# A change to a kernel

A Trainium2 kernel in raw Bass. Each change is traced through the code before it is run; then its result is given, and at the end why.

## The inputs

From the reference program:

~~~python
D_MODEL = 1024
BATCH = 1
SEQ = 256
DEPTH = 2
CHUNK = 64
PE_DIM = 256
EPS = 1e-6
M_HEADS = 4
M_DK = 256
M_DV = 256
M_QK = M_HEADS * M_DK
M_V = M_HEADS * M_DV
CONV_K = 4
R_HEADS = 4
R_DK = 256
R_DV = 512
R_QK = R_HEADS * R_DK
R_V = R_HEADS * R_DV
ROPE_BASE = 10000.0
D_FF = 4 * D_MODEL
IN_SIZES = (M_QK, M_QK, M_V, M_V, M_HEADS, M_HEADS, R_QK, R_QK, R_V, R_V, D_MODEL, D_MODEL)
N_IN = M_QK * 2 + M_V * 2 + M_HEADS * 2 + R_QK * 2 + R_V * 2 + D_MODEL * 2
F_GATE_OFFSET = M_QK * 2 + M_V * 2 + M_HEADS
GLA_HEADS = 4
GLA_VW = D_MODEL // 2
GLA_DV = GLA_VW // GLA_HEADS
GLA_KW = GLA_VW // 2
GLA_DK = GLA_KW // GLA_HEADS
GLA_LORA = 16
GLA_TAU = 16.0
GLA_CHUNK = 64
RWKV_W = D_MODEL - GLA_VW
RWKV_HEAD = 64
RWKV_HEADS = RWKV_W // RWKV_HEAD
RWKV_W_LORA = 32
RWKV_A_LORA = 32
RWKV_G_LORA = 96
RWKV_LNX_EPS = 64e-5
ATT_HEADS = 8
ATT_HEAD = D_MODEL // ATT_HEADS
IDX_HEADS = 8
IDX_DIM = 64
TOPK_MAX = 256
Q_BLOCK = 128
ROPE_THETA = 10000.0
NEG = -1e30
def setup_inputs(seed=0):
    out = dict(first_inputs(seed))
    for name, value in second_inputs(seed + 1).items():
        if name != "x":
            out[name + "_2"] = value
    return out
def setup_inputs(seed=0):
    import zlib
    import numpy as np
    out = dict(_drawn_inputs(seed))
    spreads = {}
    factors = {'conv_b': 5.812,
     'norm3_g': 3.933,
     'gla_a_b_2': 4.439,
     'gla_norm_g_2': 4.668,
     'rwkv_w2_2': 8.0,
     'rwkv_a0_2': 3.334,
     'rwkv_lnx_g_2': 2.856,
     'rwkv_lnx_b_2': 5.013}
    for name, (base, spread) in spreads.items():
        noise = np.random.default_rng([zlib.crc32(name.encode()), seed]).standard_normal(out[name].shape)
        drawn = base * np.exp(spread * noise) if base else spread * noise
        out[name] = __import__('jax').numpy.asarray(drawn.astype(out[name].dtype))
    for name, factor in factors.items():
        out[name] = (out[name] * factor).astype(out[name].dtype)
    return out
~~~

## The kernel

This version passes the check below. Parts that the changes do not touch are left out, as marked.

~~~python
from contextlib import ExitStack
import numpy as np
import concourse.bass as bass
from concourse import mybir
F32 = mybir.dt.float32
F32R = mybir.dt.float32r
U32 = mybir.dt.uint32
ALU = mybir.AluOpType
ACT = mybir.ActivationFunctionType
AXX = mybir.AxisListType.X
P = 128
D = 1024
S = 256
TT = S // P
# ... lines 15 to 20 left out
SPLIT = 2
EPS = 1e-6
HEADS = 4
# ... lines 24 to 29 left out
CHUNK, TILE = {}, {}
# ... lines 31 to 33 left out
        CHUNK[_name, _i] = _c
        TILE[_name, _i] = _t
# ... lines 36 to 54 left out
COL = {}
# ... lines 56 to 58 left out
    COL[_name] = _c
    _c += _n
COLS_A = _c
# ... lines 62 to 92 left out
KEYS, PH, PK = 128, 8, 16
JH = KEYS // 2
PAIRS = JH // 2
GT = 4
HOT = 3
# ... lines 98 to 158 left out
    _counts[_by] += 1
    LO_COUNT[_t] = (_by, _counts[_by])
LORA = 1024
G2, W2 = (slice(0, 96), slice(0, EW)), (slice(96, 128), slice(0, EW))
GA2, A2 = (slice(0, 32), slice(EW, EW + 256)), (slice(32, 64), slice(EW, 2 * EW))
EROW = {"gla_g": slice(0, GDV), "lnx_g": slice(GDV, GDV + EW), "lnx_b": slice(GDV + EW, GDV + 2 * EW)}
EROWS = GDV + 2 * EW
HALVES = tuple(slice(t * P, (t + 1) * P) for t in range(TT))
# ... lines 167 to 177 stand in the diff
EVEN_ACT = steps("side", "gates", "lnexp", "w", "a", "decays", "keys", "copied", "std")
EVEN_DVE = steps("side", "la", "cumsum", "decayed", "scores", "states", "gla")
CHUNKS = TT * CH
LEVEL_STEPS = [f"{s}{n}" for n in range(LEVELS) for s in "xd"]
RW_PE = steps("bonus", "norm", "nat", "lr", "x0", *LEVEL_STEPS[2:], "z", "y")
RW_ACT = steps("decays", "norm", "nat", "z", "std")
RW_DVE = steps("cumsum", "bonus", "norm", "tilde", "lr", *LEVEL_STEPS, "stats")
ODD_PE = steps("it", "index0", "index1", "qt0", "qt1", "L00", "L10", "qt2", "qt3", "L01", "L11", "T00", "T01", "T10", "T11",
# ... lines 186 to 189 left out
class Order:
    def __init__(self, eng, own):
        self.eng, self.own, self.count = eng, own, {}
    def __call__(self, ins, signal=None):
        s = self.own if signal is None else signal
        self.count[s] = self.count.get(s, 0) + 1
        ins.then_inc(s, 1)
        self.eng.wait_ge(s, self.count[s])
    def also(self, ins):
        self.count[self.own] = self.count.get(self.own, 0) + 1
        ins.then_inc(self.own, 1)
# ... lines 201 to 205 left out
class Common:
    def __init__(self, nc, ctx, weights):
# ... lines 208 to 212 left out
        self.raw = sb("raw", [P, RAW, TW])
        self.w_hi = sb("w_hi", [P, SPLIT, TW], F32R)
        self.w_lo = sb("w_lo", [P, SPLIT, TW], F32R)
        self.x = sb("x", [P, TT, D])
        self.act_hi = sb("act_hi", [P, KD, S], F32R)
        self.act_lo = sb("act_lo", [P, KD, S], F32R)
        self.ident_sb = sb("ident_sb", [P, P])
        self.ident = self.ident_sb[:, :]
        self.psum = [ctx.enter_context(nc.psum_tensor(f"bank{b}", [P, CW], F32)) for b in range(8)]
        self.raw_loaded = [sem(f"raw_loaded{r}") for r in range(RAW)]
        self.hi_ready = sem("hi_ready")
        self.lo_ready = sem("lo_ready")
# ... lines 225 to 227 left out
def first_block(nc, ctx, m, x_in, rows, cols, bgate, p_t, w_pe, final_row, identity, consts_a):
    raw, w_hi, w_lo, x, act_hi, act_lo, ident, psum = m.raw, m.w_hi, m.w_lo, m.x, m.act_hi, m.act_lo, m.ident, m.psum
    raw_loaded, hi_ready, lo_ready, tile_used, x_ready = m.raw_loaded, m.hi_ready, m.lo_ready, m.tile_used, m.x_ready
# ... lines 231 to 236 left out
    def cst(name):
        first, n = CONST_A[name]
        return const_a[:, first:first + n]
# ... lines 240 to 242 left out
    qk_t = sb("qk_t", [P, 16, S], F32, attention)
# ... lines 244 to 252 left out
    col = sb("col", [P, COLS_A], F32, memory)
    bgate_row = sb("bgate_row", [P, 8], F32, memory)
    shifted = sb("shifted", [P, 4, S + 3], F32, memory)
    conv = sb("conv", [P, 4, S], F32, memory)
# ... lines 257 to 262 left out
    gz = sb("gz", [P, TT, 8], F32, memory)
    gl = sb("gl", [P, 4, TT, HEADS], F32, memory)
# ... lines 265 to 291 left out
    read_act = sem("read_act")
# ... lines 293 to 297 left out
    xn_ready = sem("xn_ready")
    trans_done = sem("trans_done")
    t_hi = sem("t_hi")
    t_lo = sem("t_lo")
    gw_split = sem("gw_split")
    gate_mm = sem("gate_mm")
    gz_ready = sem("gz_ready")
    lnf_ready = sem("lnf_ready")
    lf_ready = sem("lf_ready")
    gi_ready = sem("gi_ready")
    m_ready = sem("m_ready")
    fm_ready = sem("fm_ready")
    mmask_ready = sem("mmask_ready")
    decay_ready = sem("decay_ready")
    floor_ready = sem("floor_ready")
    tap_ready = sem("tap_ready")
    conv_done = sem("conv_done")
    mqk_ready = sem("mqk_ready")
    rqk_ready = sem("rqk_ready")
    score_done = sem("score_done")
    weighed_ready = sem("weighed_ready")
    y_done = sem("y_done")
# ... lines 320 to 324 left out
    y_ready = sem("y_ready")
    merged_ready = sem("merged_ready")
    sq_ready = sem("sq_ready")
    ff_hi = sem("ff_hi")
    ff_lo = sem("ff_lo")
    pe_mm = sem("pe_mm")
    def wait_read(eng, c, layer):
        by_act, count = TAKEN[c]
        if by_act:
            eng.wait_ge(read_act, count + layer * A_LAYER["read_act"])
        else:
            eng.wait_ge(read_dve, count + layer * A_LAYER["read_dve"])
    with nc.Block() as block:
# ... lines 338 to 347 left out
        def _(pool):
            pool.dma_start(ident, identity).then_inc(ident_loaded, 16)
            for layer in range(LAYERS):
                if layer:
                    pool.wait_ge(t_lo, layer * A_LAYER["t_lo"])
                pool.dma_start(col[:, :], cols[layer]).then_inc(col_loaded, 16)
                pool.dma_start(bgate_row[:, :], bgate[layer].partition_broadcast(P)).then_inc(col_loaded, 16)
                if layer == 0:
                    pool.dma_start(const_a[:, :], consts_a).then_inc(const_loaded, 16)
                for r in range(ROWS_A):
                    if layer and r < RROW:
                        wait_read(pool, ROW_CHUNK[ROWS_A - RROW + r], layer - 1)
                    if r >= RROW:
                        if r - RROW in GAIN_ROWS:
                            pool.wait_ge(y_ready, GAIN_ROWS[r - RROW] + layer * A_LAYER["y_ready"])
                        else:
                            wait_read(pool, ROW_CHUNK[r - RROW], layer)
                    if r == ROW_OF["ffb2", 0]:
                        pool.wait_ge(t_lo, T_MG + layer * A_LAYER["t_lo"])
# ... lines 367 to 376 left out
        def _(pe):
# ... lines 378 to 381 left out
            def natural(base, k0, c, per, hi, lo, ready, tiles, half):
                for j in range(per) if tiles is None else tiles:
# ... lines 384 to 386 left out
                    for kk, t in [(n, t) for t in range(TT) for n in range(KB)] if apart else [(n, t) for n in range(KB) for t in range(TT)]:
# ... lines 388 to 392 left out
                        last = mm3(psum[2 * (c % 2) + t][:, :], hi[:, ki, ts], lo[:, ki, ts], w_hi[:, k % SPLIT, ws],
                                   w_lo[:, k % SPLIT, ws], ki == 0, ki == per * KB - 1)
# ... lines 395 to 397 left out
            def featured(base, k0, c, hi, lo, ready):
                for j in range(2):
                    k = k0 + j
                    pe.wait_ge(lo_ready, base + (k + 1))
                    for kk, f in [(kk, f) for f in range(4) for kk in range(KB)] if ready is None else [(kk, f) for kk in range(KB) for f in range(4)]:
# ... lines 403 to 407 left out
                        wh, wl = w_hi[:, k % SPLIT, ws], w_lo[:, k % SPLIT, ws]
# ... lines 409 to 412 left out
            def transposes(src, blocks, first=0):
                for b in range(first // 2, (first + blocks) // 2):
# ... lines 415 to 418 left out
                    last.then_inc(trans_done, 1)
            pe.wait_ge(ident_loaded, 16)
            for layer in range(LAYERS):
# ... lines 422 to 425 left out
                def nat(name, i, hi, lo, ready=None, tiles=None, half=None):
                    if tiles is None or 0 in tiles:
                        bank_free(CHUNK[name, i])
                    natural(base, TILE[name, i], CHUNK[name, i], PER_CHUNK[name], hi, lo, ready, tiles, half)
                def feat(name, i, hi, lo, ready=None):
                    bank_free(CHUNK[name, i])
                    featured(base, TILE[name, i], CHUNK[name, i], hi, lo, ready)
                def by_bank(first):
                    def wait(j, kk):
                        if kk % 2 == 0:
                            pe.wait_ge(t_lo, first + (j * KB + kk) // 2 + 1 + layer * A_LAYER["t_lo"])
                    return wait
                def normed(i):
                    for t in range(TT):
                        pe.wait_ge(xn_ready, TT * i + t + 1 + layer * A_LAYER["xn_ready"])
                        for k in range(KD):
                            last = nc.tensor.transpose(psum[4 + k // 2][:, (k % 2) * S + t * P:(k % 2) * S + (t + 1) * P],
                                                       gate[:, t, k * P:(k + 1) * P], ident)
                            if t == TT - 1 and k % 2:
                                last.then_inc(trans_done, 1)
                normed(0)
                def input_gates(j, kk):
                    by_bank(T_H)(j, kk)
                    if j == 0 or kk < KB - 1:
                        return
                    pe.wait_ge(gw_split, 2 + layer * A_LAYER["gw_split"])
                    for t in range(TT):
                        for k in range(KD):
                            ts = slice(t * P, (t + 1) * P)
                            last = mm3(psum[6][:, t * 8:t * 8 + 8], act_hi[:, k, ts], act_lo[:, k, ts], gw_hi[:, k, :],
# ... lines 456 to 461 stand in the diff
                lf = gl[:, 2, :, :]
# ... lines 463 to 474 stand in the diff
                                               ident[0:HEADS, 0:HEADS])
                last.then_inc(gate_mm, 1)
                for h in range(HEADS):
# ... lines 478 to 484 stand in the diff
                    def outputs(h):
                        pe.wait_ge(weighed_ready, h0 + h + 1 + layer * A_LAYER["weighed_ready"])
                        if h >= 1:
                            pe.wait_ge(y_read, HEADS * layer + h)
                        if h == 0:
                            wait_read(pe, v_chunk, layer)
                        w = weighed[:, h % 2, :]
                        nc.tensor.matmul(psum[6][:, 0:width], w[:, 0:P], values(0, h), start=True, stop=True)
                        nc.tensor.matmul(psum[7][:, 0:width], w[:, P:2 * P], values(0, h), start=True, stop=False)
                        nc.tensor.matmul(psum[7][:, 0:width], w[:, 2 * P:3 * P], values(1, h), start=False, stop=True).then_inc(y_done, 1)
                    def scores(h):
                        if h >= 2:
                            pe.wait_ge(weighed_ready, h0 + h - 1 + layer * A_LAYER["weighed_ready"])
                        bank = psum[4 + h % 2]
                        for d in range(2):
                            nc.tensor.matmul(bank[:, 0:S], qk_t[:, 8 + 2 * h + d, 0:P], qk_t[:, 2 * h + d, :], start=d == 0, stop=d == 1)
                        for d in range(2):
                            last = nc.tensor.matmul(bank[:, S:S + P], qk_t[:, 8 + 2 * h + d, P:S], qk_t[:, 2 * h + d, P:S],
# ... lines 503 to 518 left out
                attend(0, MDV + 1, lambda t, h: val_m[:, t, h, :], mqk_ready, CHUNK["mv", 1], my_read,
                       lambda i, j: nat("mo", i, act_hi, act_lo, tiles=(j,)))
                nat("gm", 0, act_hi, act_lo)
                nat("gm", 1, act_hi, act_lo, tiles=(0,))
                pe.wait_ge(y_ready, 2 + layer * A_LAYER["y_ready"])
                transposes(lambda k, t: y[:, t, k * P:(k + 1) * P], KD)
                nat("gm", 1, act_hi, act_lo, tiles=(1,))
                nat("bm", 0, mix_hi, mix_lo, by_bank(T_YM))
                nat("bm", 1, mix_hi, mix_lo)
                for i in range(4):
                    feat("rqk", i, act_hi, act_lo)
                for i in range(4):
                    nat("rv", i, act_hi, act_lo)
                attend(HEADS, RDV, lambda t, h: val_r[:, t, h * RDV:(h + 1) * RDV], rqk_ready, CHUNK["rv", 3], ry_read,
                       lambda i, j: nat("rg", i, act_hi, act_lo, tiles=(j,)))
                for i in range(2, 4):
                    nat("rg", i, act_hi, act_lo)
                nat("gr", 0, act_hi, act_lo)
                pe.wait_ge(y_ready, 6 + layer * A_LAYER["y_ready"])
                transposes(lambda k, t: y[:, t, k * P:(k + 1) * P], KD)
                nat("gr", 1, act_hi, act_lo)
                pe.wait_ge(t_lo, T_YR + 4 + layer * A_LAYER["t_lo"])
# ... lines 541 to 552 left out
                for half, (one, two) in enumerate((("ffa1", "ffa2"), ("ffb1", "ffb2"))):
                    for i in range(4):
                        feat(one, i, act_hi, act_lo, by_bank(T_H2) if half == 0 and i == 0 else None)
                    def up_half(j, kk):
                        if kk == 0:
                            pe.wait_ge(ff_lo, 4 * half + j + 1 + layer * A_LAYER["ff_lo"])
# ... lines 559 to 561 left out
                nat("peg", 0, act_hi, act_lo, by_bank(T_H3))
# ... lines 563 to 569 left out
                nat("peg", 1, act_hi, act_lo, half=half_done)
        @block.scalar
        def _(act):
            def split_hi(base, k, free=True):
                act.wait_ge(raw_loaded[k % RAW], base * (16 // RAW) + 16 * (k // RAW + 1))
                if free:
                    act.wait_ge(tile_used, base + (k - 1))
                nc.scalar.activation(w_hi[:, k % SPLIT, :], raw[:, k % RAW, :], ACT.Copy).then_inc(hi_ready, 1)
            do = Order(act, act_step)
            def mean_square(n):
# ... lines 580 to 586 left out
                do(nc.scalar.activation(front_eps[:, :], front[:, :], ACT.Identity, bias=eps, scale=1.0 / D))
                do(nc.scalar.activation(spare[:, :], eps, ACT.Sqrt))
                for t in range(TT):
# ... lines 590 to 592 left out
                    do(nc.scalar.activation(rstd[:, t:t + 1], ssq[:, t:t + 1], ACT.Sqrt, bias=front_eps[:, t:t + 1], scale=1.0 / D), std_ready)
            for layer in range(LAYERS):
                base = layer * TILES_A
                def stream(name, i, left=0):
                    for j in range(PER_CHUNK[name] - left):
                        split_hi(base, TILE[name, i] + j + SPLIT)
                def taken(name, i):
                    act.wait_ge(tile_used, base + (TILE[name, i] + PER_CHUNK[name]))
                def norm(i):
                    mean_square(3 * layer + i)
                    if i == 0 and layer == 0:
                        split_hi(0, 0, free=False)
                    if i == 0:
                        act.wait_ge(col_loaded, layer * 32 + 32)
                        do(nc.scalar.activation(gw_hi[:, :, :].rearrange("p k n -> p (k n)"), col[:, COL["gatew"]:COL["gatew"] + 64], ACT.Copy), gw_split)
                    g0 = COL[f"norm{i + 1}"]
                    first = (T_H, T_H2, T_H3)[i]
                    for b in range(KD // 2):
                        act.wait_ge(trans_done, first + b + 1 + layer * A_LAYER["trans_done"])
                        for k in (2 * b, 2 * b + 1):
                            ins = nc.scalar.activation(act_hi[:, k, :], psum[4 + b][:, (k % 2) * S:(k % 2 + 1) * S], ACT.Copy,
                                                       scale=col[:, g0 + k:g0 + k + 1])
                            do(ins, t_hi if k % 2 else None)
                def mixed(first, k0, banks=range(KD // 2)):
                    for b in banks:
                        act.wait_ge(trans_done, first + b + 1 + layer * A_LAYER["trans_done"])
                        do(nc.scalar.activation(mix_hi[:, k0 + 2 * b:k0 + 2 * b + 2, :].rearrange("p k s -> p (k s)"),
                                                psum[4 + b][:, :], ACT.Copy), t_hi)
                norm(0)
# ... lines 622 to 659 stand in the diff
                    do(nc.scalar.activation(hstd[:, :, :], stats[:, :, :, 1], ACT.Sqrt, bias=eps), hstd_ready)
                def gates(name, i, func, dst, src=None):
                    stream(name, i)
                    wait_read(act, CHUNK[name, i], layer)
                    do(nc.scalar.activation(dst, pre[:, :, :] if src is None else src, func), gated)
                for i in range(2):
                    held = merged[:, :, i * CW:(i + 1) * CW]
                    gates("mo", i, ACT.Sigmoid, held, held)
# ... lines 668 to 673 left out
                for i in range(4):
# ... lines 675 to 677 left out
                    biased("rqk", i, COL["brqk"])
                for i in range(4):
                    stream("rv", i)
                def r_outputs(h):
                    act.wait_ge(y_done, HEADS + h + 1 + layer * A_LAYER["y_done"])
                    for t in range(TT):
                        do(nc.scalar.activation(y[:, t, h * RDV:(h + 1) * RDV], psum[6 + t][:, :], ACT.Copy), ry_read if t == 1 else None)
                def held_gate(i):
                    wait_read(act, CHUNK["rg", i], layer)
                    held = gate[:, :, i * CW:(i + 1) * CW]
                    do(nc.scalar.activation(held, held, ACT.Silu), gated)
                first_tile = TILE["rg", 0]
                split_hi(base, first_tile + SPLIT)
                r_outputs(0)
                split_hi(base, first_tile + 1 + SPLIT)
                r_outputs(1)
                held_gate(0)
                split_hi(base, first_tile + 2 + SPLIT)
                r_outputs(2)
                split_hi(base, first_tile + 3 + SPLIT)
# ... lines 698 to 700 left out
                for i in range(2, 4):
                    gates("rg", i, ACT.Silu, pre[:, :, :])
# ... lines 703 to 707 left out
                stream("br", 1, left=1)
                mixed(T_MG, 0, (0, 1))
                split_hi(base, TILE["out", 0] + 1)
                mixed(T_MG, 0, (2, 3))
                stream("out", 0)
                stream("out", 1, left=1)
                norm(1)
                split_hi(base, TILE["ffa1", 0] + 1)
                for half, (one, two) in enumerate((("ffa1", "ffa2"), ("ffb1", "ffb2"))):
                    for i in range(4):
                        stream(one, i)
                        taken(one, i)
                        if 4 * half + i >= 1:
                            act.wait_ge(ff_lo, 4 * half + i + layer * A_LAYER["ff_lo"])
                        for f in range(4):
                            n = COL["bff1"] + 16 * half + 4 * i + f
                            do(nc.scalar.activation(conv[:, f, :], psum[2 * (CHUNK[one, i] % 2) + f // 2][:, (f % 2) * S:(f % 2 + 1) * S],
                                                    ACT.Relu, bias=col[:, n:n + 1]), read_act if f == 3 else None)
                        act.wait_ge(sq_ready, 4 * half + i + 1 + layer * A_LAYER["sq_ready"])
                        do(nc.scalar.activation(mix_hi[:, 4 * i:4 * i + 4, :], conv[:, :, :], ACT.Copy), ff_hi)
                    for i in range(2):
                        stream(two, i, left=1 if half and i else 0)
                norm(2)
                split_hi(base, TILE["peg", 0] + 1)
                for i in range(2):
                    stream("peg", i, left=i)
                    c = CHUNK["peg", i]
                    for t in range(TT):
                        if i and t == 0:
                            act.wait_ge(half_done, 3 + layer * A_LAYER["half_done"])
                        else:
                            taken("peg", i)
# ... lines 740 to 742 left out
        def _(dve):
            def split_lo(base, k):
                dve.wait_ge(hi_ready, base + (k + 1))
                nc.vector.tensor_tensor(w_lo[:, k % SPLIT, :], raw[:, k % RAW, :], w_hi[:, k % SPLIT, :].bitcast(F32), ALU.subtract).then_inc(lo_ready, 1)
# ... lines 747 to 749 left out
            for layer in range(LAYERS):
                base = layer * TILES_A
                def stream(name, i, left=0):
                    for j in range(PER_CHUNK[name] - left):
                        split_lo(base, TILE[name, i] + j + SPLIT)
                def taken(name, i):
                    dve.wait_ge(tile_used, base + (TILE[name, i] + PER_CHUNK[name]))
# ... lines 757 to 760 left out
                def norm(i, name=None):
                    if i:
                        dve.wait_ge(half_done, i + layer * A_LAYER["half_done"])
                        add(name, 1, 0, half_added)
                        taken(name, 1)
                        add(name, 1, 1, half_added)
                        do.done(read_dve)
                    for t in range(TT):
                        dve.wait_ge(std_ready, TT * i + t + 1 + layer * A_LAYER["std_ready"])
                        do(V.reciprocal(rstd[:, t:t + 1], rstd[:, t:t + 1]))
                        do(V.tensor_scalar(gate[:, t, :], x[:, t, :], rstd[:, t:t + 1], None, ALU.mult), xn_ready)
                    if i == 0 and layer == 0:
                        split_lo(0, 0)
                    if i == 0:
                        dve.wait_ge(col_loaded, layer * 32 + 32)
                        dve.wait_ge(gw_split, 1 + layer * A_LAYER["gw_split"])
                        V.tensor_tensor(gw_lo[:, :, :].rearrange("p k n -> p (k n)"), col[:, COL["gatew"]:COL["gatew"] + 64],
                                        gw_hi[:, :, :].rearrange("p k n -> p (k n)").bitcast(F32), ALU.subtract).then_inc(gw_split, 1)
                    g0 = COL[f"norm{i + 1}"]
                    first = (T_H, T_H2, T_H3)[i]
                    for b in range(KD // 2):
                        dve.wait_ge(t_hi, first + b + 1 + layer * A_LAYER["t_hi"])
                        for k in (2 * b, 2 * b + 1):
                            do(V.scalar_tensor_tensor(out=act_lo[:, k, :], in0=psum[4 + b][:, (k % 2) * S:(k % 2 + 1) * S],
                                                      scalar=col[:, g0 + k:g0 + k + 1], in1=act_hi[:, k, :].bitcast(F32),
                                                      op0=ALU.mult, op1=ALU.subtract), t_lo if k % 2 else None)
                def mixed(first, k0, banks=range(KD // 2)):
                    for b in banks:
                        dve.wait_ge(t_hi, first + b + 1 + layer * A_LAYER["t_hi"])
                        ks = slice(k0 + 2 * b, k0 + 2 * b + 2)
                        do(V.tensor_tensor(mix_lo[:, ks, :].rearrange("p k s -> p (k s)"), psum[4 + b][:, :],
                                           mix_hi[:, ks, :].rearrange("p k s -> p (k s)").bitcast(F32), ALU.subtract), t_lo)
                do(V.memset(shifted[:, :, 0:3], 0.0))
                do(V.memset(val_m[:, :, :, MDV:MDV + 1], 1.0))
                norm(0)
# ... lines 796 to 826 stand in the diff
                dve.wait_ge(gate_mm, 5 + layer * A_LAYER["gate_mm"])
                for h in range(HEADS):
                    m = psum[4 + h // 2][:, (h % 2) * S:(h % 2 + 1) * S]
                    for b, t, masked in ((0, 0, 1), (1, 1, 0), (2, 1, 1)):
# ... lines 831 to 839 stand in the diff
                    r = row_of("mv", i)
                    for t in range(TT):
                        do(V.tensor_tensor(val_m[:, t, 2 * i:2 * i + 2, 0:MDV], psum[2 * (CHUNK["mv", i] % 2) + t][:, :].rearrange("p (h n) -> p h n", h=2),
                                           r.rearrange("p (h n) -> p h n", h=2), ALU.add), read_dve if t else None)
                def weigh(h0, h, scale, weights_of):
                    dve.wait_ge(score_done, h0 + h + 1 + layer * A_LAYER["score_done"])
                    if h >= 2:
                        dve.wait_ge(y_done, h0 + h - 1 + layer * A_LAYER["y_done"])
                    do(V.scalar_tensor_tensor(out=weighed[:, h % 2, :], in0=psum[4 + h % 2][:, 0:3 * P], scalar=scale, in1=weights_of(h),
                                              op0=ALU.mult, op1=ALU.mult), weighed_ready)
# ... lines 850 to 852 left out
                def head_norm(n, width):
                    dve.wait_ge(hstd_ready, n + layer * A_LAYER["hstd_ready"])
                    do(V.reciprocal(hstd[:, :, :], hstd[:, :, :]))
                    for h in range(HEADS):
                        for t in range(TT):
                            ys = y[:, t, h * width:(h + 1) * width]
                            do(V.tensor_scalar(ys, ys, stats[:, t, h, 0:1], hstd[:, t, h:h + 1], ALU.subtract, ALU.mult))
                def m_output(h):
                    dve.wait_ge(y_done, h + 1 + layer * A_LAYER["y_done"])
# ... lines 862 to 868 left out
                def m_weigh(h):
                    dve.wait_ge(decay_ready, h + 1 + layer * A_LAYER["decay_ready"])
                    weigh(0, h, MDV ** -0.5, lambda h: decayed[:, h, :, :].rearrange("p b s -> p (b s)"))
                def gate_in(name, i, dst):
                    taken(name, i)
                    r = row_of(name, i)
                    for t in range(TT):
                        do(V.tensor_tensor(dst[:, t, :], psum[2 * (CHUNK[name, i] % 2) + t][:, :], r, ALU.add), read_dve if t else None)
                def gating(name, i, count, held):
# ... lines 878 to 882 left out
                    for t in range(TT):
                        ys = y[:, t, i * CW:(i + 1) * CW]
                        do(V.tensor_tensor(ys, ys, held[:, t, :], ALU.mult), y_ready if t else None)
                dve.wait_ge(floor_ready, 1 + layer * A_LAYER["floor_ready"])
                first_tile = TILE["mo", 0]
                m_weigh(0)
                m_weigh(1)
                split_lo(base, first_tile + SPLIT)
                m_output(0)
                m_weigh(2)
                split_lo(base, first_tile + 1 + SPLIT)
# ... lines 894 to 896 left out
                split_lo(base, first_tile + 2 + SPLIT)
                m_output(2)
                split_lo(base, first_tile + 3 + SPLIT)
# ... lines 900 to 902 left out
                split_lo(base, TILE["gm", 0] + SPLIT)
                gating("mo", 0, 1, merged[:, :, 0:CW])
                split_lo(base, TILE["gm", 0] + 1 + SPLIT)
# ... lines 906 to 918 left out
                def rotate(i):
                    wait_read(dve, CHUNK["rqk", i], layer)
# ... lines 921 to 986 left out
                def add(name, i, t, signal):
# ... lines 988 to 999 left out
                for half, (one, two) in enumerate((("ffa1", "ffa2"), ("ffb1", "ffb2"))):
                    for i in range(4):
                        stream(one, i)
                        wait_read(dve, CHUNK[one, i], layer)
                        do(V.tensor_tensor(conv[:, :, :], conv[:, :, :], conv[:, :, :], ALU.mult), sq_ready)
                        dve.wait_ge(ff_hi, 4 * half + i + 1 + layer * A_LAYER["ff_hi"])
# ... lines 1006 to 1037 left out
def second_block(nc, ctx, m, base, erows, ecols, lora_w, side_w, keys, ln_rows, consts_b, spill, out):
    raw, w_hi, w_lo, x, act_hi, act_lo, ident, psum = m.raw, m.w_hi, m.w_lo, m.x, m.act_hi, m.act_lo, m.ident, m.psum
    raw_loaded, hi_ready, lo_ready, tile_used = m.raw_loaded, m.hi_ready, m.lo_ready, m.tile_used
    V, A = nc.vector, nc.scalar
# ... lines 1042 to 1047 left out
    def cst(name):
        first, n = CONST_B[name]
        return const_even[:, first:first + n] if first < CONST_EVEN else const_rest[:, first - CONST_EVEN:first - CONST_EVEN + n]
# ... lines 1051 to 1180 left out
    before = {}
# ... lines 1182 to 1185 left out
        before[_k] = holder.get(buffer[_k])
# ... lines 1187 to 1205 left out
    read_act, read_dve = sem("b_read_act"), sem("b_read_dve")
# ... lines 1207 to 1232 left out
    def wait_read(eng, c):
        by, count = READ_B[c]
        eng.wait_ge(read_act if by == "act" else read_dve, count)
# ... lines 1236 to 1241 left out
        def stream(first, end, source):
            for k in range(first, end):
                wait_lo(sp, k - RAW)
                sp.dma_start(raw[:, k % RAW, :], m.weights[source + k - first]).then_inc(raw_loaded[k % RAW], 16)
        at = base + RAW
        for layer in range(LAYERS):
# ... lines 1248 to 1269 left out
    def _(pool):
# ... lines 1271 to 1279 left out
        def lo(k):
            pool.wait_ge(hi_ready, k + 1)
            nc.gpsimd.tensor_tensor(lo_of(k), raw[:, k % RAW, :], hi_of(k).bitcast(F32), ALU.subtract).then_inc(lo_pool, 1)
# ... lines 1283 to 1714 left out
    def _(act):
        do = Order(act, act_own)
        def split_hi(k):
            if k < total:
                act.wait_ge(raw_loaded[k % RAW], 16 * (k // RAW + 1))
                if before[k] is not None:
                    act.wait_ge(tile_used, before[k] + 1)
                A.activation(hi_of(k), raw[:, k % RAW, :], ACT.Copy).then_inc(hi_ready, 1)
        def stream(name, i, tiles=(0, 1)):
            for j in tiles:
                split_hi(base + TILE_B[name, i] + j + SPLIT)
        def taken(name, i):
            act.wait_ge(tile_used, base + TILE_B[name, i] + 2)
# ... lines 1728 to 1961 left out
    def _(dve):
        do = Order(dve, dve_own)
        def bcast(ap, shape):
            return ap.broadcast_to(shape)
        def split_lo(k):
            if k < total and not LO_COUNT[k - base][0]:
                dve.wait_ge(hi_ready, k + 1)
                V.tensor_tensor(lo_of(k), raw[:, k % RAW, :], hi_of(k).bitcast(F32), ALU.subtract).then_inc(lo_ready, 1)
        def stream(name, i, tiles=(0, 1)):
            for j in tiles:
                split_lo(base + TILE_B[name, i] + j + SPLIT)
        def taken(name, i):
            dve.wait_ge(tile_used, base + TILE_B[name, i] + 2)
# ... lines 1975 to 2051 left out
        do(V.scalar_tensor_tensor(out=qin[:, :, :], in0=gqk[:, 0:2, :], scalar=GDK ** -0.5, in1=eb[:, :, :], op0=ALU.mult, op1=ALU.mult))
# ... lines 2053 to 2130 left out
        for t in range(TT):
            by_pe("lr", t)
            for n, dst in enumerate((lrb, lrk)):
                for e in range(2):
                    ins = V.tensor_tensor(dst[:, t, e, :, :, :].rearrange("p f a s -> p f (a s)"), psum[4 * t + 2 * n + e][:, :].rearrange("p (f s) -> p f s", f=FT),
# ... lines 2136 to 2169 left out
        def statistics(t):
# ... lines 2171 to 2174 left out
            for h in range(RH):
                ins = V.bn_aggr(rstat[:, t, h, :], r6[:, h, :])
# ... lines 2177 to 2218 left out
        def peer_layer(layer, t0):
# ... lines 2220 to 2267 left out
            def one_hot(g):
# ... lines 2269 to 2271 left out
                for keys_at, dst in ((1, hot_j), (0, hot_i)):
                    ins = V.tensor_tensor(dst[:, g % HOT, :, :], bcast(psum[0][:, 0:KEYS].unsqueeze(1), [P, GT, KEYS]),
                                          bcast(ijg[:, keys_at, tok].unsqueeze(2), [P, GT, KEYS]), ALU.is_equal)
                ins.then_inc(hot_eq, 1)
# ... lines 2276 to 2294 left out
            def lower(o):
# ... lines 2296 to 2303 left out
                V.tensor_tensor(halves(c_lo[:, o % 2, :]), src, halves(c_hi[:, o % 2, :]).bitcast(F32), ALU.subtract).then_inc(c_lo_ready, 1)
# ... lines 2305 to 2555 left out
def _second_block_arrays(i):
# ... lines 2557 to 2559 left out
    gq, gk, gv, gg, gal, r, k, v, wl, al, gl = np.split(w_in, ends[:-1], 1)
    mr, mk, mv, mwl, mal, mgl = np.split(mu, (ends[5:-1] - ends[4]))
# ... lines 2562 to 2575 left out
    for layer in range(LAYERS):
# ... lines 2577 to 2606 left out
~~~

## The check

Each version is built for the chip and then run in the instruction-level simulator with its race detector on. The run must end, and the outputs must be finite and agree with the reference within bounds. A version can fail by a data race, a semaphore race, a deadlock, NaN or inf, wrong values, a read of memory that it has not written, or a refusal by the build. The simulator fills memory that was never written with NaN and refuses most reads of bytes that still belong to an earlier tile. The race detector takes semaphore waits and drains, with what follows from them, as order. Queue order serves between TensorE's matmuls and transposes, except in the row-tile case below; on another engine it does not order a compute instruction's write after an earlier compute instruction's read, whatever the distance. It also counts as data races, when nothing orders them, two engines on one PSUM bank and 32-partition quadrant, reads included; two matmuls from different row tiles of one tiling mode into one bank and quadrant; and two Pool instructions in which different Q7 cores both read or both write the same 16 partitions, the cores being counted from each operand's start partition. A wait on an engine's compute instruction covers its earlier compute instructions. Most reads of SBUF or PSUM bytes last written under another tensor's name are refused, padding included.

## Change 1, to the kernel above

~~~diff
--- before.py
+++ after.py
@@ -167,11 +167,11 @@
 FT = EW // P
 GP = GH // 2
 CH = P // CHUNK_T
-A_LAYER = {"conv_done": 4, "decay_ready": 4, "ff_hi": 8, "ff_lo": 8, "floor_ready": 1, "fm_ready": 1, "gate_mm": 5,
+A_LAYER = {"conv_done": 8, "decay_ready": 4, "ff_hi": 8, "ff_lo": 8, "floor_ready": 1, "fm_ready": 1, "gate_mm": 5,
            "gated": 14, "gi_ready": 1, "gw_split": 2, "gz_ready": 1, "half_done": 3, "hstd_ready": 2, "lf_ready": 1,
            "lnf_ready": 1, "m_ready": 1, "merged_ready": 2, "mmask_ready": 4, "pe_mm": 1, "read_act": 16, "read_dve": 28,
            "rqk_ready": 4, "ry_read": 4, "score_done": 8, "sq_ready": 8, "stats_ready": 2, "std_ready": 6, "t_hi": 28,
-           "t_lo": 28, "tap_ready": 4, "trans_done": 28, "weighed_ready": 8, "xn_ready": 6, "y_done": 8, "y_ready": 6}
+           "t_lo": 28, "tap_ready": 8, "trans_done": 28, "weighed_ready": 8, "xn_ready": 6, "y_done": 8, "y_ready": 6}
 def steps(*names):
     return {name: i + 1 for i, name in enumerate(names)}
 EVEN_PE = steps("side", "la", "w", "a", "g", "scores", "keys", "kv", "o")
@@ -456,6 +456,7 @@
                                        gw_lo[:, k, :], k == 0, k == KD - 1)
                     last.then_inc(gate_mm, 1)
                 feat("mqk", 0, act_hi, act_lo, input_gates)
+                feat("mqk", 1, act_hi, act_lo)
                 if layer == 0:
                     pe.wait_ge(const_loaded, 16)
                 pe.wait_ge(lf_ready, 1 + layer * A_LAYER["lf_ready"])
@@ -463,12 +464,12 @@
                 nc.tensor.matmul(psum[7][:, 0:HEADS], cst("cum"), lf[:, 0, :], start=True, stop=True)
                 nc.tensor.matmul(psum[7][:, HEADS:2 * HEADS], cst("ones"), lf[:, 0, :], start=True, stop=False)
                 nc.tensor.matmul(psum[7][:, HEADS:2 * HEADS], cst("cum"), lf[:, 1, :], start=False, stop=True).then_inc(gate_mm, 1)
-                feat("mqk", 1, act_hi, act_lo)
+                feat("mqk", 2, act_hi, act_lo)
                 pe.wait_ge(gi_ready, 1 + layer * A_LAYER["gi_ready"])
                 for t in range(TT):
                     last = nc.tensor.transpose(psum[6][0:HEADS, t * P:(t + 1) * P], gi[:, t, :], ident)
                 last.then_inc(gate_mm, 1)
-                feat("mqk", 2, act_hi, act_lo)
+                feat("mqk", 3, act_hi, act_lo)
                 pe.wait_ge(m_ready, 1 + layer * A_LAYER["m_ready"])
                 for t in range(TT):
                     last = nc.tensor.transpose(psum[7][:, 8 + t * HEADS:8 + (t + 1) * HEADS], mrow[:, t * P:(t + 1) * P],
@@ -478,7 +479,6 @@
                     sel = cst("headsel")[0:HEADS, h * P:(h + 1) * P]
                     last = nc.tensor.matmul(psum[4 + h // 2][:, (h % 2) * S:(h % 2 + 1) * S], sel, mrow[:, :], start=True, stop=True)
                 last.then_inc(gate_mm, 1)
-                feat("mqk", 3, act_hi, act_lo)
                 nat("mv", 0, act_hi, act_lo)
                 nat("mv", 1, act_hi, act_lo)
                 def attend(h0, width, values, qk_ready, v_chunk, y_read, between):
@@ -622,38 +622,58 @@
                 split_hi(base, 1, free=layer > 0)
                 if layer == 0:
                     act.wait_ge(const_loaded, 16)
-                act.wait_ge(gz_ready, 1 + layer * A_LAYER["gz_ready"])
-                do(nc.scalar.activation(gl[:, 0, :, :], gz[:, :, 4:8], ACT.Abs))
-                do(nc.scalar.activation(gl[:, 0, :, :], gl[:, 0, :, :], ACT.Exp, scale=-1.0))
-                do(nc.scalar.activation(gl[:, 1, :, :], gl[:, 0, :, :], ACT.Ln, bias=cst("one")), lnf_ready)
+                def gate_logs():
+                    act.wait_ge(gz_ready, 1 + layer * A_LAYER["gz_ready"])
+                    do(nc.scalar.activation(gl[:, 0, :, :], gz[:, :, 4:8], ACT.Abs))
+                    do(nc.scalar.activation(gl[:, 0, :, :], gl[:, 0, :, :], ACT.Exp, scale=-1.0))
+                    do(nc.scalar.activation(gl[:, 1, :, :], gl[:, 0, :, :], ACT.Ln, bias=cst("one")), lnf_ready)
                 def biased(name, i, bias):
                     taken(name, i)
                     for f in range(4):
                         n = bias + 4 * i + f
                         do(nc.scalar.activation(shifted[:, f, 3:], psum[2 * (CHUNK[name, i] % 2) + f // 2][:, (f % 2) * S:(f % 2 + 1) * S],
                                                 ACT.Identity, bias=col[:, n:n + 1]), read_act if f == 3 else None)
-                def silu(i):
-                    act.wait_ge(conv_done, i + 1 + layer * A_LAYER["conv_done"])
-                    do(nc.scalar.activation(qk_t[:, 4 * i:4 * i + 4, :], conv[:, :, :], ACT.Silu), mqk_ready)
-                for i in range(4):
-                    stream("mqk", i)
-                    if i >= 1:
-                        act.wait_ge(conv_done, i + layer * A_LAYER["conv_done"])
-                    biased("mqk", i, COL["bmqk"])
-                    if i >= 1:
-                        silu(i - 1)
-                    for f in range(4):
+                def biased_pair(i, a):
+                    if a == 0:
+                        taken("mqk", i)
+                    if i:
+                        act.wait_ge(conv_done, 2 * (i - 1) + a + 1 + layer * A_LAYER["conv_done"])
+                    for f in (2 * a, 2 * a + 1):
+                        n = COL["bmqk"] + 4 * i + f
+                        do(nc.scalar.activation(shifted[:, f, 3:], psum[2 * (CHUNK["mqk", i] % 2) + f // 2][:, (f % 2) * S:(f % 2 + 1) * S],
+                                                ACT.Identity, bias=col[:, n:n + 1]), read_act if f == 3 else None)
+                def taps(i, a):
+                    for f in (2 * a, 2 * a + 1):
                         w, b = COL["convw"] + 4 * i + f, COL["convb"] + 4 * i + f
                         do(nc.scalar.activation(conv[:, f, :], shifted[:, f, 0:S], ACT.Identity, bias=col[:, b:b + 1], scale=col[:, w:w + 1]),
-                           tap_ready if f == 3 else None)
+                           tap_ready if f % 2 else None)
+                def silu(i, a):
+                    act.wait_ge(conv_done, 2 * i + a + 1 + layer * A_LAYER["conv_done"])
+                    do(nc.scalar.activation(qk_t[:, 4 * i + 2 * a:4 * i + 2 * a + 2, :], conv[:, 2 * a:2 * a + 2, :], ACT.Silu), mqk_ready if a else None)
+                for i in range(4):
+                    stream("mqk", i, left=1)
+                    if i:
+                        taps(i - 1, 1)
+                        silu(i - 1, 0)
+                    split_hi(base, TILE["mqk", i] + 1 + SPLIT)
+                    if i:
+                        silu(i - 1, 1)
+                    biased_pair(i, 0)
+                    taps(i, 0)
+                    biased_pair(i, 1)
+                    if i == 0:
+                        gate_logs()
+                stream("mv", 0, left=1)
+                taps(3, 1)
+                silu(3, 0)
+                split_hi(base, TILE["mv", 0] + 1 + SPLIT)
+                silu(3, 1)
                 act.wait_ge(fm_ready, 1 + layer * A_LAYER["fm_ready"])
                 do(nc.scalar.activation(floor[:, :, :], gl[:, 0, :, :], ACT.Exp, scale=-1.0), floor_ready)
                 for h in range(HEADS):
                     act.wait_ge(mmask_ready, h + 1 + layer * A_LAYER["mmask_ready"])
                     do(nc.scalar.activation(decayed[:, h, 0:2, :], decayed[:, h, 0:2, :], ACT.Exp, bias=gi[:, 0, h:h + 1], scale=-1.0))
                     do(nc.scalar.activation(decayed[:, h, 2, :], decayed[:, h, 2, :], ACT.Exp, bias=gi[:, 1, h:h + 1], scale=-1.0), decay_ready)
-                stream("mv", 0)
-                silu(3)
                 stream("mv", 1)
                 def head_std(n):
                     act.wait_ge(stats_ready, n + layer * A_LAYER["stats_ready"])
@@ -796,31 +816,47 @@
                 split_lo(base, 1)
                 if layer == 0:
                     dve.wait_ge(const_loaded, 16)
-                dve.wait_ge(gate_mm, 1 + layer * A_LAYER["gate_mm"])
-                for t in range(TT):
-                    do(V.tensor_tensor(gz[:, t, :], psum[6][:, t * 8:t * 8 + 8], bgate_row[:, :], ALU.add), gz_ready if t else None)
-                dve.wait_ge(lnf_ready, 1 + layer * A_LAYER["lnf_ready"])
-                do(V.scalar_tensor_tensor(out=gl[:, 2, :, :], in0=gz[:, :, 4:8], scalar=0.0, in1=gl[:, 1, :, :], op0=ALU.min, op1=ALU.subtract), lf_ready)
-                def convolve(i):
-                    dve.wait_ge(tap_ready, i + 1 + layer * A_LAYER["tap_ready"])
+                def gate_inputs():
+                    dve.wait_ge(gate_mm, 1 + layer * A_LAYER["gate_mm"])
+                    for t in range(TT):
+                        do(V.tensor_tensor(gz[:, t, :], psum[6][:, t * 8:t * 8 + 8], bgate_row[:, :], ALU.add), gz_ready if t else None)
+                def log_forget():
+                    dve.wait_ge(lnf_ready, 1 + layer * A_LAYER["lnf_ready"])
+                    do(V.scalar_tensor_tensor(out=gl[:, 2, :, :], in0=gz[:, :, 4:8], scalar=0.0, in1=gl[:, 1, :, :], op0=ALU.min, op1=ALU.subtract), lf_ready)
+                def convolve(i, a):
+                    dve.wait_ge(tap_ready, 2 * i + a + 1 + layer * A_LAYER["tap_ready"])
                     for j in range(1, 4):
-                        for f in range(4):
+                        for f in (2 * a, 2 * a + 1):
                             w = COL["convw"] + 16 * j + 4 * i + f
                             ins = V.scalar_tensor_tensor(out=conv[:, f, :], in0=shifted[:, f, j:j + S], scalar=col[:, w:w + 1],
                                                          in1=conv[:, f, :], op0=ALU.mult, op1=ALU.add)
-                            do(ins, conv_done if j == 3 and f == 3 else None)
-                stream("mqk", 0)
-                convolve(0)
+                            do(ins, conv_done if j == 3 and f % 2 else None)
+                stream("mqk", 0, left=1)
+                gate_inputs()
+                split_lo(base, TILE["mqk", 0] + 1 + SPLIT)
+                convolve(0, 0)
+                log_forget()
+                stream("mqk", 1, left=1)
+                convolve(0, 1)
+                split_lo(base, TILE["mqk", 1] + 1 + SPLIT)
                 dve.wait_ge(gate_mm, 2 + layer * A_LAYER["gate_mm"])
                 do(V.tensor_copy(gl[:, 3, :, :].rearrange("p t h -> p (t h)"), psum[7][:, 0:2 * HEADS]))
                 do(V.tensor_tensor(gi[:, :, :], gz[:, :, 0:4], gl[:, 3, :, :], ALU.subtract), gi_ready)
-                stream("mqk", 1)
-                convolve(1)
+                convolve(1, 0)
+                stream("mqk", 2, left=1)
+                convolve(1, 1)
+                split_lo(base, TILE["mqk", 2] + 1 + SPLIT)
                 dve.wait_ge(gate_mm, 3 + layer * A_LAYER["gate_mm"])
                 do(V.tensor_copy(grow[:, :], psum[6][0:HEADS, 0:S]))
                 do(V.tensor_tensor_scan(mrow[:, :], grow[:, :], grow[:, :], 0.0, ALU.max, ALU.max), m_ready)
-                stream("mqk", 2)
-                convolve(2)
+                convolve(2, 0)
+                stream("mqk", 3, left=1)
+                convolve(2, 1)
+                split_lo(base, TILE["mqk", 3] + 1 + SPLIT)
+                convolve(3, 0)
+                stream("mv", 0, left=1)
+                convolve(3, 1)
+                split_lo(base, TILE["mv", 0] + 1 + SPLIT)
                 dve.wait_ge(gate_mm, 4 + layer * A_LAYER["gate_mm"])
                 do(V.tensor_tensor(gl[:, 0, :, :].rearrange("p t h -> p (t h)"), gl[:, 3, :, :].rearrange("p t h -> p (t h)"),
                                    psum[7][:, 8:8 + 2 * HEADS], ALU.add), fm_ready)
@@ -831,9 +867,10 @@
                         dst, src = decayed[:, h, b, :], m[:, t * P:(t + 1) * P]
                         ins = V.tensor_tensor(dst, src, cst("mask"), ALU.add) if masked else V.tensor_copy(dst, src)
                         do(ins, mmask_ready if b == 2 else None)
-                    if h % 2:
-                        split_lo(base, TILE["mqk", 3] + h // 2 + SPLIT)
-                convolve(3)
+                for i in range(2):
+                    if i:
+                        stream("mv", i)
+                    taken("mv", i)
                 for i in range(2):
                     stream("mv", i)
                     taken("mv", i)
~~~

### Trace

1. Hunks in order.
 - A_LAYER: `conv_done` 4 to 8, `tap_ready` 4 to 8.
 - PE: `feat("mqk", 1..3)` each move one place ahead of the gate matmuls on banks 6, 7 and 4/5.
 - ACT: gate logs become `gate_logs()`. Bias, taps and silu work on pairs of `shifted`, `conv` and `qk_t`. `mv` 0 splits and silu 3 move ahead of the decay Exps.
 - DVE: gate steps become `gate_inputs()` and `log_forget()`. `convolve(i, a)` works on pairs, and the weight splits are spread out.
 - DVE tail: two splits and `convolve(3)` go, and a loop over `mv` holding `stream` and `taken` comes in ahead of the existing loop.

2. Semaphore totals. `tap_ready` fires on `f % 2`, once per (i, a), 8 per layer. `conv_done` fires at `j == 3 and f % 2`, also 8. `mqk_ready` fires on `a` only, 4 as before. `read_act` fires at f == 3, so mqk still gives 4. All agree with the constants.

3. Pair buffers: can ACT overwrite `shifted` or `conv` under DVE? `biased_pair(1, 0)` waits `conv_done` 1, `convolve(0, 0)`; `biased_pair(1, 1)` waits 2. At i=3 the waits are 5 and 6. `taps(1, 0)` rewrites conv 0:2 after `silu(0, 0)`, which passed through `do`, so ACT waited for its completion. `taps(3, 1)` follows `silu(2, 1)` the same way. For i=0 of layer 1, earlier readers lie a layer back, behind `taken` and the waits of that layer. The pair waits close this.

4. Early circular wait? PE `feat("mqk", 0, ..., input_gates)` needs tiles 0 and 1, split beforehand. DVE does tile 2, then `gate_inputs` (`gate_mm` 1, issued inside feat 0), then tile 3. ACT splits 2 and 3, then `biased_pair(0, 0)`, `taps(0, 0)`, `biased_pair(0, 1)`, `gate_logs`. DVE `convolve(0, 0)` needs tap 1, `log_forget` needs `gate_logs`, and `convolve(0, 1)` needs tap 2, which follows ACT's tile 4, free once tile 2 is used. PE feat 1 needs tiles 2 and 3, both ahead. Each step has its predecessor.

5. Middle and last trips. `gate_mm` 2 is waited on after tile 5's split and `gate_mm` 3 after tile 7's; `gate_mm` 4 comes after the mv 0 splits. PE issues each after the corresponding feat, whose tiles DVE has split by then. `m_ready` comes before `convolve(2, 0)`. No cycle appears.

6. Bank 6 and 7 reuse. The gi transposes into bank 6 wait `gi_ready`, which follows DVE's gz reads of bank 6 and copy of bank 7. The mrow transposes into bank 7 wait `m_ready`, after the grow read. Ordered.

7. The removed `convolve(3)` stood after the decay loop, which reads `m = psum[4 + h // 2]`. Formerly `silu(3)` waited on its `conv_done`, so the fourth `mqk_ready` implied that DVE had finished with banks 4 and 5. Now `silu(3, 1)` waits `conv_done` 8, reached before DVE waits on `gate_mm` 4. PE `scores(0)` writes `psum[4]` with no printed wait other than for h >= 2, and mv 0 and mv 1 tiles need only splits and ACT reads done before the decay loop. Does another line close it? The start of `attend` is among lines 503 to 518, left out. On the printed lines the order that `mqk_ready` carried is gone; a matmul write and a VectorE read of one bank and quadrant is the collision described in the Trainium skill's PSUM page. This is a strong suspicion with one hidden spot.

8. DVE tail as it now reads: `for i in range(2): if i: stream("mv", i)` then `taken("mv", i)`, followed by the kept `for i in range(2): stream("mv", i); taken("mv", i); r = row_of("mv", i)`. The hunk's counts (9 old, 10 new) confirm that both loops stand. With two tiles per chunk, let mqk be tiles 0 to 7, mv 8 to 11, mo 0 tiles 12 and 13.

9. Splits issued: 10 and 11 before `gate_mm` 4; 12 and 13 in the first loop; then 10, 11, 12 and 13 again in the second. That gives four surplus `lo_ready` increments per layer.

10. Does the first loop hang? `taken("mv", 1)` needs tiles 10 and 11 used. Their lo parts exist, and mv 1's bank pair was freed by ACT's mqk 3 read. Tiles 12 and 13 hi need tiles 10 and 11 used, and ACT reaches `stream("mv", 1)` after `mmask_ready`, which DVE has given. It passes.

11. The second split of 10 computes `raw[:, 10 % RAW, :]` minus `w_hi[:, 0, :]` into `w_lo[:, 0, :]`. Its only wait, `hi_ready` at 11, was met long ago. `w_hi` slot 0 now holds tile 12, and `w_lo` slot 0 holds tile 12's low part. The raw slot was released by the first `lo_ready` for tile 10; the DMA that refills it with tile 10 + RAW is not held by this second read. The first block's SP lines are left out; the second block's shape is `wait_lo(sp, k - RAW)`.

12. Are the repeats ordered against the earlier writes of `w_lo`? The repeats of tiles 10 and 11 and the writes of tiles 12 and 13 before them are DVE writes with no self-wait between; `taken("mv", 1)` says nothing about tile 12's split. Against PE: `lo_ready` already covers tile 12 from the first loop, and `bank_free` for mo 0 can be met once DVE has read mv 0. `nat("mo", 0, tiles=(0,))` may then read `w_lo` slot 0 while the second `stream("mv", 1)` rewrites slots 0 and 1. Nothing orders that write after the read.

13. Could values survive? The last repeats of 12 and 13 restore good numbers if raw still holds them, so wrong values are not the first certain symptom. The surplus increments then let PE's `pe.wait_ge(lo_ready, ...)` pass up to four tiles early for mo and later chunks, reading `w_lo` while DVE writes it. `lo_ready` is raised by DVE alone in the printed lines of this block, so the fault reads as data, not as a semaphore race.

14. Weighing. The repeated splits break the tile handshake on every schedule: unordered `w_lo` writes against PE reads, and raw reads against the refill. The lost `mqk_ready` order on banks 4 and 5 points to the same class, subject to hidden lines. No deadlock precedes either. Wrong values could follow, but the detector should meet the unordered accesses first. The forecast is a data race.

Verdict before the run: it fails with a data race (chance of passing: 3 in 100).

### Result

The version failed with a data race.

~~~text
RaceCondition: Single-core race (core 0)
READ(raw) without proper synchronization with prior op WRITE(raw) that updates raw_loaded2 to 64, but this READ only waited on raw_loaded2 >= 48. The prior op is SDMA packets on HWDGE queue of SP (qSPDynamicHW) engines 0,1,2,3,4,5,6,7,8,9,10,11,12,13,14,15 (#15 on engine 0).
Prior Instruction I-91 :  SP DMACopy out=[dt.float32@raw_set+4096:[[8192, 128], [1, 2048]], R64[SP_bcreg0_lo:SP_bcreg0_hi]] in=[dt.float32@weights_set:R[SP_tmp_89][[2048, 128], [1, 2048]], R64[SP_bcreg0_lo:SP_bcreg0_hi]] queue=qSPDynamicHW mode=Copy oob_is_err=True cce_op=AluOpType.bypass single_packet=False ant_dge_precooked=True  update:S[raw_loaded2]+=16
Current Instruction I-9328 : DVE TensorTensor wait:S[hi_ready]>=11 out=[dt.float32r@w_lo_set:[[4096, 128], [1, 2048]]] in=[dt.float32@raw_set+4096:[[8192, 128], [1, 2048]], dt.float32@w_hi_set:[[4096, 128], [1, 2048]]] op=AluOpType.subtract  update:S[lo_ready]++1
~~~

## Trying a fix

Steps 8, 9 and 11 found it: `hi_ready` 11 is tile 10's repeat, ordered only behind `raw_loaded2` 48, while tile 14's load makes it 64. Repair: one `mv` loop, without the repeats. Step 7's banks 4 and 5 likely need a wait on `mmask_ready`.

~~~diff
--- before.py
+++ after.py
@@ -517,4 +517,5 @@
                     outputs(3)
                 pe.wait_ge(mmask_ready, HEADS + layer * A_LAYER["mmask_ready"])
+                pe.wait_ge(mmask_ready, HEADS + layer * A_LAYER["mmask_ready"])
                 attend(0, MDV + 1, lambda t, h: val_m[:, t, h, :], mqk_ready, CHUNK["mv", 1], my_read,
                        lambda i, j: nat("mo", i, act_hi, act_lo, tiles=(j,)))
@@ -871,7 +872,4 @@
                     if i:
                         stream("mv", i)
-                    taken("mv", i)
-                for i in range(2):
-                    stream("mv", i)
                     taken("mv", i)
                     r = row_of("mv", i)
~~~

Each tile is now split once, so `lo_ready` again counts tiles and no late read of `raw` remains. The fourth `mmask_ready` of a layer follows every decay read of banks 4 and 5, before `scores(0)` and `scores(1)` write them. It needs only `gate_mm` 5, issued earlier by PE, so no cycle arises. The remaining risk lies in left-out lines and in pair orders that the first race hid; a pass is likely. Chance of passing: 87 in 100.

The patched version passed the check.

The run confirms that one `mv` loop cures the reported race, and the early splits and pair work stay; the patched version was not run on a chip. The new wait on `mmask_ready` orders nothing new: the patch's context line directly above it is the same wait, already in the code before the patch. So the try's "Step 7's banks 4 and 5 likely need a wait on `mmask_ready`" is false, since that wait was there, and only the second hunk cures. "It needs only `gate_mm` 5" is false: DVE first waits for `tap_ready` 8 and `gate_mm` 4.

## Why change 1 failed

A read of `raw` has to be ordered against the DMA that refills its slot; the rule comes from the message. Before the change, the unconditional `stream("mv", i)` was the only split of tiles 10 to 13, so none was read again after its release.

A chip is exposed too, since engines there synchronise only through semaphores, as the Trainium skill's architecture page says. The chip's result is not run.

The trace in hindsight. Steps 8, 9 and 11 decided it, and the recount agrees with four surplus increments per layer.

Step 13's "up to four tiles early" holds for layer 0. By step 9's own count a second layer would carry eight; `LAYERS` is not printed.

Step 11 took the SP gate from the second block's form; the message confirms the missing order, not that gate.

Step 7's strong suspicion on banks 4 and 5 is false. The wait for `HEADS + layer * A_LAYER["mmask_ready"]` that the patch shows as context before `attend` already puts `scores(0)` after every decay read of these banks. It stood among the left-out lines 503 to 518, so the printed kernel did not show it. Step 14 should not have weighed the suspicion as a lost order.

To carry over. When weight splits are moved earlier in a hand-synchronised stream, list the tile index of every split call left on the engine, since a tile split twice reads a slot already released and advances the ready count too far. Check in particular that a rewritten loop header replaces the old one and does not stand beside it.
